# A change to a kernel

A Trainium2 kernel in Tile. Each change is traced through the code before it is run; then its result is given, and at the end why.

## The inputs

From the reference program:

~~~python
D_MODEL = 1024
BATCH = 1
SEQ = 1024
DEPTH = 1
DEC_BATCH = 8
DEC_SEQ = 4
PAST_LEN = 4096
PAGE_SIZE = 128
GDN_HEADS = 8
GDN_DK = 64
GDN_DV = 64
GDN_CONV = 4
GDN_CHUNK = 64
GDN_QK_DIM = GDN_HEADS * GDN_DK
GDN_V_DIM = GDN_HEADS * GDN_DV
GDN_CONV_DIM = 2 * GDN_QK_DIM + GDN_V_DIM
MLA_HEADS = 8
MLA_NOPE = 64
MLA_ROPE = 32
MLA_V = 64
MLA_KV_RANK = 128
MLA_Q_DIM = MLA_HEADS * (MLA_NOPE + MLA_ROPE)
ROPE_THETA = 10000.0
ATTN_Q_BLOCK = 128
MIX_WIDTH = GDN_V_DIM + MLA_HEADS * MLA_V
IN_SPLITS = (GDN_CONV_DIM, GDN_V_DIM, GDN_HEADS, GDN_HEADS, MLA_Q_DIM, MLA_KV_RANK, MLA_ROPE)
IN_DIM = sum(IN_SPLITS)
D_FF = 2816
N_MOD = 9
NORM_EPS = 1e-6
kernel_name = "hybrid_gdn_mla_macaron_adaln_step"
~~~

The reference program's inputs, by name, type and shape:

~~~text
x_prompt: float32 [1, 1024, 1024]
x_sample: float32 [8, 4, 1024]
cache_ckv: float32 [1, 320, 128, 128]
cache_krope: float32 [1, 320, 128, 32]
state_conv: float32 [1, 8, 3, 1536]
state_gdn: float32 [1, 8, 8, 64, 64]
page_table: int32 [8, 32]
c_prompt: float32 [1, 1024]
c_sample: float32 [8, 1024]
ada_w: float32 [1, 1024, 9216]
ada_b: float32 [1, 9216]
norm_ffn1: float32 [1, 1024]
ffn1_wi: float32 [1, 1024, 5632]
ffn1_wo: float32 [1, 2816, 1024]
norm_mix: float32 [1, 1024]
w_in: float32 [1, 1024, 2992]
gdn_conv_w: float32 [1, 4, 1536]
gdn_a_log: float32 [1, 8]
gdn_dt_bias: float32 [1, 8]
gdn_norm: float32 [1, 64]
mla_qn_norm: float32 [1, 64]
mla_qr_norm: float32 [1, 32]
mla_ckv_norm: float32 [1, 128]
mla_kr_norm: float32 [1, 32]
mla_kn_norm: float32 [1, 64]
mla_w_uk: float32 [1, 128, 8, 64]
mla_w_uv: float32 [1, 128, 8, 64]
w_out: float32 [1, 1024, 1024]
norm_ffn2: float32 [1, 1024]
ffn2_wi: float32 [1, 1024, 5632]
ffn2_wo: float32 [1, 2816, 1024]
~~~

## The kernel

This version passes the check below. Parts that the changes do not touch are left out, as marked.

~~~python
from contextlib import ExitStack
import numpy as np
import concourse.bass as bass
import concourse.tile as tile
from concourse import mybir
F32 = mybir.dt.float32
F32R = mybir.dt.float32r
I32 = mybir.dt.int32
AF = mybir.ActivationFunctionType
ALU = mybir.AluOpType
AX = mybir.AxisListType
PSUM = bass.MemoryType.PSUM
DRAM = bass.MemoryType.DRAM
P = 128
D = 1024
KT = D // P
NP = 1024
NSEQ = 8
NQ = 4
NS = NSEQ * NQ
NT = NP + NS
NB = 3
BW = NT // NB
NTL = 9
NMOD = 9
NROW = 1 + NSEQ
EPS = 1e-6
H = 8
PAST = 4096
CH = 2
ORDER = "k0 k1 m0 m1 m2 k2 k3 c0 I0 m3 m4 m5 F0 q0 q1 q2 q3 v0 v1 v2 v3 z0 z1 z2 z3"
PSQ = 3
# ... lines 33 to 38 stand in the diff
class Banks:
    def __init__(self, **pools):
        self.pools = pools
    def tile(self, shape, dtype, tag, name):
        return self.pools[tag].tile(shape, dtype, tag=tag, name=name)
class Kernel:
    def __init__(self, tc, ins, outs, dbg=None):
        self.tc, self.nc, self.i, self.o = tc, tc.nc, ins, outs
# ... lines 47 to 50 left out
    def pool(self, name, **kw):
        return self.ctx.enter_context(self.tc.tile_pool(reuse_waits="tile", name=name, **kw))
    def split(self, raw, shape, lo_eng=None):
# ... lines 54 to 56 left out
        nc.scalar.copy(hi, raw)
# ... lines 58 to 61 left out
    def load_cols(self, w, c0, n):
        raw = self.wraw.tile([P, KT, P], F32, tag="wraw", name="wraw")
        self.nc.sync.dma_start(out=raw[:, :, :n], in_=w[:, c0:c0 + n].rearrange("(k p) c -> p k c", p=P))
        return raw
    def load_rows(self, w, r0):
        raw = self.wraw.tile([P, D], F32, tag="wraw", name="wraw")
        self.nc.sync.dma_start(out=raw, in_=w[r0:r0 + P, :])
        return raw
    def mm3(self, out, whi, wlo, ahi, alo, first, last):
# ... lines 71 to 73 left out
        nc.tensor.matmul(out, wlo, ahi, start=False, stop=last)
# ... lines 75 to 86 left out
    def weights(self):
        e = ExitStack()
        self.wraw = e.enter_context(self.tc.tile_pool(reuse_waits="tile", name="wraw", bufs=3))
        self.wsp = e.enter_context(self.tc.tile_pool(reuse_waits="tile", name="wsp", bufs=1))
        return e
    def residents(self):
        e = ExitStack()
        xp = e.enter_context(self.tc.tile_pool(reuse_waits="tile", name="xp", bufs=1, side="right"))
# ... lines 95 to 97 left out
        return tp.tile(shape, F32, tag="r", name=name, bufs=self.rbufs)
    def segs(self, c0, n):
        out, at = [], c0
        while at < c0 + n:
            b = at // BW
            m = min((b + 1) * BW, c0 + n) - at
            out.append((b, at - b * BW, m, at - c0))
# ... lines 105 to 152 left out
    def ada(self, m0, nm, tp, ps, tag, bufs=0):
# ... lines 154 to 156 left out
        for j in range(2 * nm):
            c0 = m0 * D + j * 512
            for kp in range(4):
                raw = (tp.tile([P, 2, 512], F32, tag="adaw", name="adaw", bufs=bufs) if bufs
                       else self.wraw.tile([P, 2, 512], F32, tag="wraw", name="adaw"))
                nc.sync.dma_start(out=raw, in_=w[kp * 256:(kp + 1) * 256, c0:c0 + 512].rearrange("(k p) c -> p k c", p=P))
# ... lines 163 to 168 left out
        nc.scalar.copy(row[:np_], acc[:np_])
# ... lines 170 to 173 left out
        for j in range(2 * nm):
            m, k0 = m0 + j // 2, (j % 2) * 4
            nc.vector.tensor_tensor(out=self.modT[:, m, k0:k0 + 4, :], in0=pt[:, :, j, 0:NROW],
                                    in1=bias[:, m, k0:k0 + 4].unsqueeze(2).to_broadcast([P, 4, NROW]), op=ALU.add)
        for m in range(m0, m0 + nm):
# ... lines 179 to 188 left out
    def norm(self, mscale, mshift, tp, ps, between=None):
        nc = self.nc
        W = BW // 4
        ss = ps.tile([P, 512], F32, tag="C", name="ss")
# ... lines 193 to 211 left out
        for b in range(NB):
            x = self.xb[b]
            rb = ps.tile([P, 512], F32, tag="B" if b == 2 else "C", name="rb")
# ... lines 215 to 219 left out
            if n < BW:
# ... lines 221 to 226 left out
                nc.scalar.copy(hi[:, :, n:], t)
                nc.vector.tensor_tensor(out=lo[:, :, n:], in0=t, in1=f(hi[:, :, n:]), op=ALU.subtract)
            for k in range(KT):
# ... lines 230 to 233 left out
                if k in LOP:
                    nc.scalar.activation(t[:, :n], t[:, :n], AF.Identity, bias=sh)
                    nc.scalar.copy(hi[:, k, :n], t[:, :n])
# ... lines 237 to 241 left out
    def residual(self, b, d, m, ps, tp):
        nc = self.nc
        x = self.xb[b]
        n = BW if b < NB - 1 else BW - NS
        nc.vector.scalar_tensor_tensor(out=x[:, d, :n], in0=ps[:, :n], scalar=self.modT[:, m, d, 0:1], in1=x[:, d, :n],
                                       op0=ALU.mult, op1=ALU.add)
        if n < BW:
            t = tp.tile([P, NS], F32, tag="rt", name="rt", bufs=2)
# ... lines 250 to 256 stand in the diff
        def up(ff):
            gw = self.split(self.load_cols(wi, ff * P, P), (KT, P))
            uw = self.split(self.load_cols(wi, F + ff * P, P), (KT, P))
            res = []
            for b in range(NB):
                pg = ps.tile([P, 2, 512], F32, tag="A", name="pg")
                for g, (whi, wlo) in enumerate((gw, uw)):
                    for k in range(KT):
                        self.mm3(pg[:, g, :BW], whi[:, k, :], wlo[:, k, :], self.hhi[b][:, k, :], self.hlo[b][:, k, :], k == 0, k == KT - 1)
                    if g == 0:
                        hook(3.5)
                s = tp.tile([P, BW], F32, tag="fs", name="fs", bufs=2)
                nc.scalar.activation(s, pg[:, 0, :BW], AF.Silu)
                a = tp.tile([P, BW], F32, tag="fa", name="fa", bufs=2)
                nc.vector.tensor_tensor(out=a, in0=s, in1=pg[:, 1, :BW], op=ALU.mult)
                hl = tp.tile([P, 2, BW], F32R, tag="a", name="ahl", bufs=8)
                nc.scalar.copy(hl[:, 0], a)
                nc.vector.tensor_tensor(out=hl[:, 1], in0=a, in1=f(hl[:, 0]), op=ALU.subtract)
# ... lines 275 to 281 stand in the diff
                    po = ps.tile([P, 512], F32, tag="B", name="po")
                    for n, (ff, act) in enumerate(chunk):
                        self.mm3(po[:, :BW], ws[n][0][:, d * P:(d + 1) * P], ws[n][1][:, d * P:(d + 1) * P],
# ... lines 285 to 291 stand in the diff
        for c in chunks:
            cur = []
            for n, ff in enumerate(c):
                cur.append((ff, up(ff)))
# ... lines 296 to 305 stand in the diff
                for k in range(4):
                    nc.tensor.transpose(pt[:n, k, :], self.xb[b][:, 4 * g + k, cb:cb + n], self.ident)
                nc.vector.tensor_copy(yt[:n, 512 * g:512 * g + 512], pt[:n].rearrange("p a b -> p (a b)"))
            for r, m, p, t0 in parts:
                nc.sync.dma_start(out=self.rows_of(self.o["y_prompt"], self.o["y_sample"], p, t0, m), in_=yt[r:r + m])
    def key_tables(self, tp, ps, tag):
        nc, i = self.nc, self.i
# ... lines 313 to 331 left out
    def split_small(self, src, name, tmp, pool):
        nc = self.nc
        raw = tmp([P, 512], "sraw")
# ... lines 335 to 343 left out
    def proj_weights(self, eng=None):
# ... lines 345 to 347 left out
        m = sum(n for _, n in pieces)
        raw = self.wraw.tile([P, KT, P], F32, tag="wraw", name="wraw")
        at = 0
        for c0, n in pieces:
            nc.sync.dma_start(out=raw[:, :, at:at + n], in_=w[:, c0:c0 + n].rearrange("(k p) c -> p k c", p=P))
# ... lines 353 to 355 left out
        nc.scalar.copy(hi[:, :, :m], raw[:, :, :m])
        (eng or nc.gpsimd).tensor_tensor(out=lo[:, :, :m], in0=raw[:, :, :m], in1=f(hi[:, :, :m]), op=ALU.subtract)
        return hi, lo, m
    def proj(self, evac, ps, post=None):
        self.waiting.append((evac, post))
# ... lines 361 to 363 left out
        while self.worder and len(self.wready) < 3:
            self.wready.append(self.proj_weights())
        for b in range(NB):
            for (evac, post), (hi, lo, m) in zip(self.waiting, self.wready):
# ... lines 368 to 371 left out
                if b == NB - 1 and post is not None:
                    (self.active if n == 1 else self.held).append(post)
                if n == 1:
                    self.hook()
        del self.wready[:n]
        self.waiting = []
    def hook(self):
        done = object()
        for g in list(self.active):
            if next(g, done) is done:
                self.active.remove(g)
    def to_row(self, row):
        def evac(b, pp, m):
            self.nc.scalar.copy(row[:m, b * BW:(b + 1) * BW], pp[:m, :BW])
        return evac
    def to_tokens(self, row, m, ps, sink):
        nc = self.nc
        for t0, n, sz in ((0, 4, P), (4, 4, P), (8, 1, NS)):
            pt = ps.tile([P, 4, P], F32, tag="B", name="ptk")
            for t in range(n):
                c0 = (t0 + t) * P
                nc.tensor.transpose(pt[:sz, t, :m], row[:m, c0:c0 + sz], self.ident[:m, :m])
            sink(t0, n, sz, pt)
    def rsqrt(self, y, v, t):
        nc = self.nc
        nc.vector.tensor_scalar(y.bitcast(I32), v.bitcast(I32), -0.5, float(0x5f3759df), ALU.mult, ALU.add)
        for _ in range(3):
# ... lines 399 to 401 left out
    def pow_rs(self, out, ss, n, scale, tp, post=None, bufs=2):
# ... lines 403 to 412 left out
    def mixer_consts(self, mp, tp, ps):
# ... lines 414 to 418 left out
        self.convw = mp.tile([P, 4, 12], F32, name="convw")
        nc.vector.tensor_copy(self.convw, pt[:, 0, 0:48].rearrange("p (j m) -> p j m", m=12))
        st = tp.tile([24, 1536], F32, tag="stc", name="stc")
        nc.scalar.dma_start(out=st, in_=i["state_conv"][0].rearrange("s j c -> (s j) c"))
        self.stT = mp.tile([P, 12, 24], F32, name="stT")
        pt = ps.tile([P, 512], F32, tag="B", name="pt")
        for m in range(12):
# ... lines 426 to 431 stand in the diff
            setattr(self, nm, t)
        self.cpsel = mp.tile([P, 2, P], F32, name="cpsel")
        nc.vector.memset(self.cpsel, 0.0)
        for cp in range(2):
            nc.vector.memset(self.cpsel[cp * 64:cp * 64 + 64, cp, :], 1.0)
        self.g_q = mp.tile([P, 96], F32, name="g_q")
        for n, nm, d in ((0, "mla_qn_norm", 64), (64, "mla_qr_norm", 32)):
            nc.scalar.dma_start(out=self.g_q[:, n:n + d], in_=i[nm][0].rearrange("(o n) -> o n", o=1).to_broadcast([P, d]))
        self.g_ckv = self.bcast_load(mp, i["mla_ckv_norm"][0], P, "g_ckv")
        self.g_kr = self.bcast_load(mp, i["mla_kr_norm"][0], 32, "g_kr")
        self.g_kn = self.bcast_load(mp, i["mla_kn_norm"][0], 64, "g_kn")
        self.g_alog = self.bcast_load(mp, i["gdn_a_log"][0], H, "g_alog")
        self.g_dt = self.bcast_load(mp, i["gdn_dt_bias"][0], H, "g_dt")
    def gates(self, row, mp, tp, ps):
        nc = self.nc
        tb = mp.tile([P, NTL, 48], F32, name="tb")
# ... lines 448 to 453 left out
        sh = [P, NTL, H]
        new = lambda name: mp.tile(sh, F32, name=name)
# ... lines 456 to 478 left out
        al = mp.tile([P, H], F32, name="al")
# ... lines 480 to 488 left out
        self.gc = mp.tile([P, 8, H], F32, name="gc")
# ... lines 490 to 492 left out
        self.egc = mp.tile([P, 8, H], F32, name="egc")
# ... lines 494 to 496 left out
        self.ekd = mp.tile([P, 8, H], F32, name="ekd")
        nc.scalar.activation(self.ekd.rearrange("p t h -> p (t h)"), kd, AF.Exp)
        self.begc = mp.tile([P, 8, H], F32, name="begc")
        nc.vector.tensor_tensor(out=self.begc, in0=self.egc, in1=self.beta[:, 0:8, :], op=ALU.mult)
        self.eglS = mp.tile([P, 8, 2, 4], F32, name="eglS")
# ... lines 502 to 505 left out
        pb = ps.tile([P, 512], F32, tag="B", name="pb")
        bt = self.beta[:, 0:8, :].rearrange("p t h -> p (t h)")
        for cp in range(2):
            q = slice(cp * 64, cp * 64 + 64)
            nc.tensor.matmul(pb[q, 0:64], bt[q, :], self.ident[q, q], start=True, stop=True)
        nc.vector.tensor_copy(self.bi, pb[:, 0:64])
        nc.vector.tensor_copy(self.betaK, self.beta[:, 0:8, :])
        self.alpha = mp.tile([NS, H], F32, name="alpha")
# ... lines 514 to 516 left out
    def decay(self, m, mp, tp, ps):
# ... lines 518 to 542 left out
    def conv(self, m, tp, ps, post):
        nc = self.nc
        W = NP + 3 + 7 * NSEQ
        raw = self.r(tp, [P, W], "raw")
        sraw = raw[:, NP + 3:].rearrange("p (s r) -> p s r", r=7)
        def evac(b, pp, mm):
            n = BW if b < NB - 1 else BW - NS
            nc.scalar.copy(raw[:, 3 + b * BW:3 + b * BW + n], pp[:, :n])
            if n < BW:
                nc.scalar.copy(sraw[:, :, 3:7], pp[:, n:BW].rearrange("p (s q) -> p s q", q=NQ))
        self.proj(evac, ps, post(raw))
    def taps(self, m, raw, tp):
# ... lines 555 to 562 stand in the diff
        n = W - 3
        nc.scalar.activation(y[:, :n], raw[:, 0:n], AF.Copy, scale=self.convw[:, 0, m:m + 1])
        for j in range(1, 4):
            nc.vector.scalar_tensor_tensor(out=y[:, :n], in0=raw[:, j:j + n], scalar=self.convw[:, j, m:m + 1], in1=y[:, :n],
                                           op0=ALU.mult, op1=ALU.add)
        nc.scalar.activation(raw[:, :NP], y[:, :NP], AF.Silu)
        nc.scalar.activation(raw[:, NP:NT].rearrange("p (s q) -> p s q", q=NQ), y[:, NP + 3:W].rearrange("p (s r) -> p s r", r=7)[:, :, 0:4], AF.Silu)
        return raw, y
    def tok_l2(self, yt, post, tp, ps):
        nc = self.nc
        tok = self.r(tp, [P, NTL, 2, 64], "tok")
        ss = tp.tile([P, NTL * 2], F32, tag="tss", name="tss", bufs=2)
        nc.gpsimd.memset(ss[:, 16:18], 1.0)
        def sink(t0, n, sz, pt):
# ... lines 577 to 580 left out
            nc.scalar.copy(tok[:sz, t0:t0 + n].rearrange("p t r d -> p t (r d)"), pv)
        self.to_tokens(yt, P, ps, sink)
        rs = tp.tile([P, NTL * 2], F32, tag="trs", name="trs", bufs=2)
        self.pow_rs(rs, ss, NTL * 2, 1.0, tp, post)
# ... lines 585 to 594 left out
    def channels(self, tok, ps, out):
        nc = self.nc
        for g in range(2):
# ... lines 598 to 600 left out
            nc.scalar.copy(out[:, 512 * g:512 * (g + 1)], pt)
    def pair_products(self, lT, rT, dm, ps):
        nc = self.nc
        for r in range(2):
            pk = ps.tile([P, 8, 64], F32, tag="B", name="pk")
            q = slice(r * 64, r * 64 + 64)
            for t in range(8):
                for cp in range(2):
                    c0 = t * P + cp * 64
                    nc.tensor.matmul(pk[cp * 64:cp * 64 + 64, t, :], lT[q, c0:c0 + 64], rT[q, c0:c0 + 64], start=True, stop=True)
# ... lines 611 to 616 left out
    def dram(self):
        dp = self.pool("dram", bufs=1, space=DRAM)
# ... lines 619 to 622 left out
        self.qr_d = t("qr_d", [NTL, P, 768])
        self.v_d = t("v_d", [8, P, 512])
        self.a_d = t("a_d", [P, 8, H, 64])
        self.t_d = t("t_d", [P, 2, 32, 32])
        self.tn_d = t("tn_d", [P, 32, 32])
        self.smp_d = t("smp_d", [3, NQ, NSEQ, 512])
        self.smps_d = t("smps_d", [2, NQ, NSEQ, H])
        self.smpo_d = t("smpo_d", [NQ, NSEQ, 512])
        self.z_d = t("z_d", [4, P, NT])
# ... lines 632 to 646 stand in the diff
        dm = self.load_dm(m, tp)
        yield
        a = self.pair_products(kT, kT, dm, ps)
# ... lines 650 to 663 stand in the diff
        self.nc.sync.dma_start(out=kT, in_=self.kT_d[m])
        dm = self.load_dm(m, tp)
        yield
        self.channels(qd, ps, yt)
        self.nc.sync.dma_start(out=self.qd_d[m], in_=yt[:, :NP])
        yield
        self.to_dram(self.qk_d, m, self.pair_products(kT, qT, dm, ps))
    def load_dm(self, m, tp):
        dm = self.r(tp, [P, 8, 2, 64], "dml")
        self.nc.sync.dma_start(out=dm.rearrange("p t r i -> p (t r i)"), in_=self.dm_d[m])
        return dm
# ... lines 675 to 681 stand in the diff
                for r in range(2):
                    nc.vector.tensor_tensor(out=tok[:, t0:t0 + n, r, :], in0=pt[:, 0:n, r * 64:r * 64 + 64],
                                            in1=self.beta[:, t0:t0 + n, 2 * m + r].unsqueeze(2).to_broadcast([P, n, 64]), op=ALU.mult)
            else:
                nc.vector.tensor_copy(tok[:sz, 8].rearrange("p r d -> p (r d)"), pt[:sz, 0, :])
        self.to_tokens(yt, P, ps, sink)
        self.to_dram(self.vb_d, m, tok[:, 0:8])
        self.smp_out(2, m, tok)
    def invert(self, tp, rp):
        nc = self.nc
        M = tp.tile([P, 2, 32, 32], F32, name="M")
        low = self.r(rp, [P, 32, 32], "low")
        nc.sync.dma_start(out=low.rearrange("p a b -> p (a b)"), in_=self.i["k_low"].to_broadcast([P, 1024]))
        for b in range(2):
            for cp in range(2):
                r = cp * 64 + b * 32
                with nc.allow_non_contiguous_dma(reason="rows of 32 words"):
                    nc.sync.dma_start(out=M[cp * 64:cp * 64 + 64, b], in_=self.a_d[r:r + 32, :, :, b * 32:b * 32 + 32].rearrange("j t h i -> (t h) j i"))
        yield
        nc.gpsimd.tensor_tensor(out=M, in0=M, in1=self.bi.rearrange("p (b i) -> p b i", b=2).unsqueeze(2).to_broadcast([P, 2, 32, 32]), op=ALU.mult)
        yield
        yield
        for b in range(2):
            nc.gpsimd.memset(M[:, b].rearrange("p c i -> p (c i)")[:, 0::33], 1.0)
        for j in range(31):
            n, w = 31 - j, j + 1
            sh = [P, 2, n, w]
            t = tp.tile([P, 2 * n * w], F32, tag="inv", name="inv", bufs=1)
            tv = t.rearrange("p (b i c) -> p b i c", b=2, c=w)
            nc.vector.tensor_tensor(out=tv, in0=M[:, :, j, 0:w].unsqueeze(2).to_broadcast(sh), in1=M[:, :, j, j + 1:].unsqueeze(3).to_broadcast(sh), op=ALU.mult)
            nc.vector.tensor_tensor(out=M[:, :, j + 1:, 0:w], in0=M[:, :, j + 1:, 0:w], in1=tv, op=ALU.subtract)
            yield
        for b in range(2):
            X = self.r(rp, [P, 32, 32], "X")
            nc.gpsimd.tensor_tensor(out=X, in0=M[:, b].rearrange("p i c -> p c i"), in1=low.rearrange("p i c -> p c i"), op=ALU.mult)
            nc.sync.dma_start(out=self.t_d[:, b], in_=X)
            yield
        X = self.r(rp, [P, 32, 32], "X")
        nc.gpsimd.tensor_tensor(out=X, in0=M[:, 0], in1=low, op=ALU.mult)
        nc.sync.dma_start(out=self.tn_d, in_=X)
        yield
    def rope(self, r, n, out, tp, t0=0):
# ... lines 724 to 754 left out
        self.proj(self.to_row(row), ps, self.mla_q_post(m, row, tp, ps))
    def mla_q_post(self, m, row, tp, ps):
        nc = self.nc
        yield
        tok = self.r(tp, [P, NTL, P], "mqt")
        def sink(t0, n, sz, pt):
            nc.scalar.copy(tok[:sz, t0:t0 + n, :], pt[:sz, 0:n, :])
        self.to_tokens(row, P, ps, sink)
        nc.sync.dma_start(out=self.qr_d[0:8, :, m * P:(m + 1) * P].rearrange("t p c -> p t c"), in_=tok[:, 0:8])
        nc.sync.dma_start(out=self.qr_d[8, :NS, m * P:(m + 1) * P], in_=tok[:NS, 8])
    def mla_q_finish(self, t, rp, tp):
        nc = self.nc
        sz = P if t < 8 else NS
        q = self.r(rp, [P, 1, H, 96], "mq")
        if sz < P:
            nc.vector.memset(q, 0.0)
        qf = q.rearrange("p t h d -> p (t h d)")
        nc.sync.dma_start(out=qf[:sz], in_=self.qr_d[t, :sz])
        sq = self.r(rp, [P, H, 96], "mqs")
        nc.scalar.activation(sq, q[:, 0], AF.Square)
        ss = tp.tile([P, 3, 2, H], F32, tag="hs2", name="hs2", bufs=2)
        for n, (d0, d1) in enumerate(((0, 64), (64, 96))):
            nc.vector.tensor_reduce(out=ss[:, 0, n], in_=sq[:, :, d0:d1], axis=AX.X, op=ALU.add)
            nc.vector.tensor_scalar(ss[:, 0, n], ss[:, 0, n], 1.0 / (d1 - d0), EPS, ALU.mult, ALU.add)
        yield
        self.rsqrt(*(ss[:, n].rearrange("p a h -> p (a h)") for n in (1, 0, 2)))
        for n, (d0, d1) in enumerate(((0, 64), (64, 96))):
            nc.vector.tensor_tensor(out=q[:, 0, :, d0:d1], in0=q[:, 0, :, d0:d1], in1=ss[:, 1, n].unsqueeze(2).to_broadcast([P, H, d1 - d0]), op=ALU.mult)
        nc.gpsimd.tensor_tensor(out=q[:, 0], in0=q[:, 0], in1=self.g_q.unsqueeze(1).to_broadcast([P, H, 96]), op=ALU.mult)
        yield
        self.rope(q[:, :, :, 64:96], H, q[:, :, :, 64:96], tp, t)
        if sz == P:
            nc.sync.dma_start(out=self.qc_d[t], in_=qf)
        else:
            nc.gpsimd.tensor_copy(self.qs, q[:NS, 0])
        yield
    def mla_c(self, tp, mp, ps, rp):
        nc, o = self.nc, self.o
        row = self.r(rp, [P, NT], "ckr")
        self.proj(self.to_row(row), ps, self.mla_c_post(row, tp, mp, ps, rp))
    def mla_c_post(self, row, tp, mp, ps, rp):
        nc, o = self.nc, self.o
        yield
        c = self.r(rp, [P, NTL, 1, P], "ctok")
        nc.vector.memset(c[:, 8], 0.0)
        def sink(t0, n, sz, pt):
            nc.scalar.copy(c[:sz, t0:t0 + n, 0, :], pt[:sz, 0:n, :])
# ... lines 802 to 810 left out
        for t0, n, sz in ((0, 4, P), (4, 4, P), (8, 1, NS)):
# ... lines 812 to 815 left out
            nc.scalar.copy(self.cTh[:, t0 * P:t0 * P + w], pt[:, :w])
            nc.vector.tensor_tensor(out=self.cTl[:, t0 * P:t0 * P + w], in0=pt[:, :w], in1=f(self.cTh[:, t0 * P:t0 * P + w]), op=ALU.subtract)
            if t0 == 8:
                nc.scalar.copy(self.csT, pt[:, :NS])
# ... lines 820 to 822 left out
        self.kr = mp.tile([P, NTL, 1, 32], F32, name="kr")
# ... lines 824 to 828 left out
        for t in range(NTL):
# ... lines 830 to 841 left out
            if sz < P:
                nc.gpsimd.tensor_copy(self.rsn, rs[:NS])
                continue
# ... lines 845 to 847 left out
            nc.scalar.copy(v, pv)
# ... lines 849 to 852 left out
            nc.gpsimd.tensor_copy(kc[:, :, 64:96], self.kr[:, t, :, :].to_broadcast([P, H, 32]))
            nc.sync.dma_start(out=self.kc_d[t], in_=kc.rearrange("p h d -> p (h d)"))
    def proj_z(self, m, tp, ps):
        nc = self.nc
        zt = self.r(tp, [P, NT], "zt")
        self.proj(lambda b, pp, mm: nc.scalar.activation(zt[:, b * BW:(b + 1) * BW], pp[:, :BW], AF.Silu), ps)
        nc.sync.dma_start(out=self.z_d[m], in_=zt)
    def mixer_start(self):
        self.rbufs = 9
        self.wready, self.active, self.held = [], [], []
        self.waiting, self.together_n = [], 3
        first = {"k": 512, "q": 0, "v": 1024, "c": 2832, "m": 2064, "z": 1536}
        self.worder = [[(2048, 16), (2960, 32)]] + [[(first[t[0]] + int(t[1]) * P, P)] for t in ORDER.split() if t[0] in first]
        while len(self.wready) < 3:
            self.wready.append(self.proj_weights(WENG and self.nc.vector))
    def mixer_in(self):
        nc, tc = self.nc, self.tc
        order = ORDER.split()
        c = self.keep
        self.eglK = c.tile([P, 17, 4], F32, name="eglK")
        self.bi = c.tile([P, 64], F32, name="bi")
        self.betaK = c.tile([P, 8, H], F32, name="betaK")
        self.qs = c.tile([NS, H, 96], F32, name="qs")
        self.cs = c.tile([NS, P], F32, name="cs")
# ... lines 877 to 883 stand in the diff
                if t[0] == "k":
                    self.conv(4 + m, tp, ps, lambda raw: self.gdn_k(m, raw, tp, ps))
                elif t[0] == "q":
                    self.conv(m, tp, ps, lambda raw: self.gdn_q(m, raw, tp, ps))
                elif t[0] == "v":
                    self.conv(8 + m, tp, ps, lambda raw: self.gdn_v(m, raw, tp, ps))
                elif t[0] == "c":
                    self.mla_c(ml, mp, ps, tp)
                elif t[0] == "m":
                    self.mla_q(m, tp, ps)
                elif t[0] == "z":
                    self.proj_z(m, tp, ps)
                elif t[0] == "I":
                    self.active.append(self.invert(ml, tp))
                elif t[0] == "F":
                    self.active.append(self.in_turn([self.mla_q_finish(t, tp, ml) for t in range(NTL)]))
            with tc.tile_pool(reuse_waits="tile", name="tw0", bufs=1) as t0:
                row = self.r(tp, [P, NT], "bakr")
                self.proj(self.to_row(row), ps)
                start(order.pop(0), None)
                start(order.pop(0), None)
                self.mixer_consts(mp, t0, ps)
                self.active.append(self.in_turn([self.gates(row, mp, t0, ps)] + [self.decay(m, mp, tp, ps) for m in range(2)]))
                while order[0][0] == "m":
                    start(order.pop(0), None)
                while self.active:
                    self.hook()
            self.active = [self.in_turn([self.decay(m, mp, tp, ps) for m in range(2, 4)])] + self.held
            with tc.tile_pool(reuse_waits="tile", name="ml", bufs=1) as ml:
                self.wuv = self.split_small(self.i["mla_w_uv"][0].rearrange("r h d -> r (h d)"), "wuv", lambda s, nm: self.r(tp, s, nm), ml)
                for t in order:
# ... lines 915 to 918 left out
                        self.conv(m, tp, ps, lambda raw: self.gdn_q(m, raw, tp, ps))
                    elif t[0] == "v":
                        self.conv(8 + m, tp, ps, lambda raw: self.gdn_v(m, raw, tp, ps))
                    elif t[0] == "c":
                        self.mla_c(ml, mp, ps, tp)
                    elif t[0] == "m":
                        self.mla_q(m, tp, ps)
                    elif t[0] == "z":
                        self.proj_z(m, tp, ps)
                    elif t[0] == "I":
                        self.active.append(self.invert(ml, tp))
                    elif t[0] == "S":
                        self.active.append(self.gdn_sample(tp))
                    elif t[0] == "F":
                        self.active.append(self.in_turn([self.mla_q_finish(t, tp, ml) for t in range(NTL)]))
                nc.vector.tensor_copy(self.eglK[0:64, 0:16, :], self.eglS[0:64].rearrange("p t c q -> p (t c) q"))
                nc.vector.tensor_copy(self.eglK[64:P, 1:17, :], self.eglS[64:P].rearrange("p t c q -> p (t c) q"))
                while self.active:
                    self.hook()
                for g in range(3):
                    pt = ps.tile([P, 4, P], F32, tag="B", name="pnc")
                    for m in range(4):
                        nc.tensor.transpose(pt[:27, m, :], self.ncv[:, 4 * g + m, :], self.ident)
                    nv = self.r(tp, [27, 512], "ncvo")
                    nc.vector.tensor_copy(nv, pt[:27].rearrange("p m c -> p (m c)"))
# ... lines 944 to 949 stand in the diff
    def mix_tiles(self):
        self.mix = [self.hp.tile([P, KT, BW], F32, tag=f"hi{b}", name=f"mix{b}") for b in range(NB)]
    def mix_at(self, k, rows, c0, n):
        return [(self.mix[b][rows, k, cb:cb + m], off, m) for b, cb, m, off in self.segs(c0, n)]
    def mix_split(self, b, tp):
        nc = self.nc
        m = self.mix[b]
# ... lines 957 to 961 left out
        for k in range(0, KT, 2):
            nc.scalar.copy(hi[:, k:k + 2], m[:, k:k + 2])
            nc.vector.tensor_tensor(out=lo[:, k:k + 2], in0=m[:, k:k + 2], in1=f(hi[:, k:k + 2]), op=ALU.subtract)
        return hi, lo
    def gdn_out(self, o, sz, c0, tp, ps, tag):
# ... lines 967 to 981 left out
        nc.sync.dma_start(out=zt[:, :, :sz], in_=self.z_d[:, :, c0:c0 + sz].rearrange("m p c -> p m c"))
        for v, off, n in self.mix_at(slice(0, 4), slice(0, P), c0, sz):
            nc.vector.scalar_tensor_tensor(out=v, in0=pt[:, :, off:off + n], scalar=self.g_gdn, in1=zt[:, :, off:off + n], op0=ALU.mult, op1=ALU.mult)
    def scan_gen(self, tp, ps, tag):
        nc = self.nc
        S = tp.tile([P, 4, 64], F32, tag="S", name="S0", bufs=2)
# ... lines 988 to 990 left out
        def prep(T):
# ... lines 992 to 995 left out
            us = tp.tile([P, H, 32], F32, tag="sU", name="sU", bufs=1)
# ... lines 997 to 1006 left out
            for cp in range(2):
# ... lines 1008 to 1011 left out
                nc.vector.scalar_tensor_tensor(out=us[r1], in0=pU[r1], scalar=-1.0, in1=self.betaK[r1, T, :].unsqueeze(2).to_broadcast([32, H, 32]), op0=ALU.mult, op1=ALU.mult)
                for h in range(H):
                    nc.tensor.matmul(pV[r0, h, :], us[r1, h, :], tt[r1, h, 32:64], start=True, stop=True)
                nc.scalar.copy(tt[r0, :, 32:64], pV[r0])
# ... lines 1016 to 1021 left out
            for cp in range(2):
# ... lines 1023 to 1025 left out
                nc.scalar.copy(d["w"][:, cp], pw)
# ... lines 1027 to 1030 left out
            for cp in range(2):
                for hp in range(2):
# ... lines 1033 to 1035 left out
                    nc.scalar.copy(st[s][half(cp)], pu[half(cp)].rearrange("p (q r) d -> p q r d", r=2)[:, :, hp, :])
# ... lines 1037 to 1039 left out
        for s in range(17):
# ... lines 1041 to 1053 left out
            last = S
            S = tp.tile([P, 4, 64], F32, tag="S", name="S", bufs=2)
            srows = allp or half(act[0][0])
            if not allp:
                other = half(1 - act[0][0])
                nc.vector.tensor_copy(S[other], last[other])
            nc.vector.tensor_tensor(out=S[srows], in0=last[srows], in1=self.eglK[srows, s, :].unsqueeze(2).to_broadcast([srows.stop - srows.start, 4, 64]), op=ALU.mult)
# ... lines 1061 to 1068 left out
            for hp, n in act:
                d, cp = ds[n // 2], n % 2
                for q in range(4):
                    nc.tensor.matmul(po[half(cp), q, :], d["qd"][half(hp), q, cp * 64:cp * 64 + 64], last[half(hp), q, :], start=True, stop=True)
            for hp, n in act:
                nc.scalar.copy(ds[n // 2]["o"][half(n % 2), :, hp, :], po[half(n % 2)])
# ... lines 1075 to 1090 left out
    def gdn_sample(self, tp, ps, tag):
# ... lines 1092 to 1110 left out
        def sums(out):
            n = 32
            while n > 1:
# ... lines 1114 to 1118 left out
        for t in range(NQ):
# ... lines 1120 to 1125 left out
            yield from sums(vp)
# ... lines 1127 to 1135 left out
            yield from sums(o[:, t, :])
# ... lines 1137 to 1144 left out
    def mla_prompt_gen(self, tp, ps):
# ... lines 1146 to 1156 left out
        for r in range(2):
            for g in range(2):
                cs = slice(512 * g, 512 * g + 512)
                nc.scalar.copy(qk[r]["khi"][96:104, cs], one[96:104])
                nc.scalar.copy(qk[r]["klo"][96:104, cs], zero[96:104])
# ... lines 1162 to 1164 left out
        def prep(h):
# ... lines 1166 to 1174 left out
            for n in ("q", "k"):
                hi, lo = T[n + "hi"], T[n + "lo"]
                for g in range(2):
# ... lines 1178 to 1181 left out
                    nc.scalar.copy(hi[:96, cs], pt[:96])
# ... lines 1183 to 1185 left out
            for qi in range(8):
                qc = slice(qi * P, qi * P + P)
                for c in range(0, qi + 1, 4):
# ... lines 1189 to 1196 left out
                    if qi == 5 and c == 0:
                        nc.scalar.copy(vhi[:, :, o], v)
# ... lines 1199 to 1203 left out
            for g in range(2):
# ... lines 1205 to 1208 left out
                nc.scalar.copy(T["qhi"][96:104, cs], t[96:104])
                nc.vector.tensor_tensor(out=T["qlo"][96:104, cs], in0=t[96:104], in1=f(T["qhi"][96:104, cs]), op=ALU.subtract)
            yield
        late, done, pas = [], [], {}
        def pv(h, qc, k, off, hi, lo):
            vhi, vlo = va[h % 2]
            if k == 0:
                pas[h, qc] = ps.tile([P, 512], F32, tag="V", name="pa")
            last = k == ORDER[qc][-1]
            self.mm3(pas[h, qc][:, off:], vhi[:, k], vlo[:, k], hi[:, off:], lo[:, off:], k == 0, last)
            if last:
                raw = tp.tile([P, 512], F32, tag="rc", name="rc", bufs=2)
                nc.scalar.copy(raw, pas.pop((h, qc)))
                done.append([2, h, qc, raw])
        def finish(h, qc, raw):
# ... lines 1224 to 1229 left out
            pb = ps.tile([P, 512], F32, tag="B", name="pb")
            for t in range(4):
                nc.tensor.matmul(pb[rows, t * P:t * P + P], rl[:, t:t + 1].to_broadcast([P, 64]), self.ident, start=True, stop=True)
            for v, o, n in self.mix_at(4 + h // 2, rows, qc * 512, 512):
                nc.vector.tensor_tensor(out=v, in0=pb[rows, o:o + n], in1=raw[rows, o:o + n], op=ALU.mult)
        def behind(lag):
            if len(late) > lag:
                pv(*late.pop(0))
            for d in list(done):
                d[0] -= 1
                if d[0] < 0:
                    finish(*d[1:])
                    done.remove(d)
        ORDER = ((0, 3, 2, 1), (0, 7, 6, 5, 1, 2, 3, 4))
        def products(h):
            T = qk[h % 2]
            for qc in range(2):
                for k in ORDER[qc]:
# ... lines 1248 to 1258 left out
                    nc.scalar.copy(hi[:, off:], pf[:, off:])
                    nc.gpsimd.tensor_tensor(out=lo[:, off:], in0=pf[:, off:], in1=f(hi[:, off:]), op=ALU.subtract)
                    late.append((h, qc, k, off, hi, lo))
                    behind(2)
                    yield
        for _ in prep(0):
            yield
        for h in range(H):
            nxt = prep(h + 1) if h + 1 < H else iter(())
            for _ in products(h):
                for _ in range(2):
                    next(nxt, None)
                yield
            for _ in nxt:
                yield
        while late or done:
            behind(0)
            yield
    def sample_gen(self, tp, ps):
# ... lines 1278 to 1280 left out
        B = lambda shape, name: ps.tile(shape, F32, tag="B", name=name)
# ... lines 1282 to 1288 left out
        def fetch():
# ... lines 1290 to 1292 left out
            if c % 2 == 0:
                krs.append(T([P, 16, 32], "krh", tag="krh", bufs=3))
            pieces.append(T([P, 8 * P], "ck", tag="ck", bufs=NBUF))
# ... lines 1296 to 1310 left out
        for g in range(2):
            pt = B([P, 512], "pwk")
            for h in range(4):
                c0 = (4 * g + h) * 64
                nc.tensor.transpose(pt[:64, h * P:(h + 1) * P], wuk[:, c0:c0 + 64], self.ident)
            nc.vector.tensor_copy(wukT[:, 4 * g:4 * g + 4, :], pt[:64].rearrange("p (h r) -> p h r", h=4))
            yield
        pa = B([P, H, NSEQ, NQ], "pqa")
        for h in range(H):
            nc.tensor.matmul(pa[:, h].rearrange("p s q -> p (s q)"), wukT[:, h, :], qsT[0:64, h, :], start=True, stop=True)
        qah, qal = (tp.tile([P, NSEQ, H, NQ], F32R, name=n) for n in ("qah", "qal"))
        qabs = T([P, NSEQ, H, NQ], "qabs", tag="sc", bufs=1)
        nc.vector.tensor_copy(qabs, pa.rearrange("p h s q -> p s h q"))
# ... lines 1324 to 1366 left out
        for _ in range(NBUF):
# ... lines 1368 to 1371 left out
        def half(s, g, pS, ss):
# ... lines 1373 to 1377 left out
            nc.scalar.copy(rx.rearrange("p j (a q) -> p (j a) q", q=NQ), rs.unsqueeze(2).to_broadcast([P, P, NQ]))
# ... lines 1379 to 1383 left out
            nc.scalar.copy(kT, pK)
# ... lines 1385 to 1391 left out
            nc.scalar.copy(sc, pR)
# ... lines 1393 to 1398 left out
            if g == 1:
                yield from soft(s)
        def soft(s):
# ... lines 1402 to 1410 left out
            for g in range(2):
# ... lines 1412 to 1414 left out
                nc.scalar.copy(pr[:, g].rearrange("p j m a -> p (j m a)"), pt)
# ... lines 1416 to 1424 left out
            for _ in range(4):
# ... lines 1426 to 1431 left out
        prev = None
        for n in range(8 * NSEQ + 1):
            cur = None
            if n < 8 * NSEQ:
                while len(pieces) <= n // 4 * 2 + 1:
# ... lines 1437 to 1444 left out
                nc.scalar.copy(hi, pt)
# ... lines 1446 to 1449 left out
            if prev is not None:
                pn, phi, plo = prev
# ... lines 1452 to 1468 left out
                if m == 3:
                    beside.append(half(s, g, pS, ss))
            prev = cur
        while beside:
# ... lines 1473 to 1525 left out
    def together(self, gens, filler):
        gens = [[0.0, *g] for g in gens]
        fill = [0.0, *filler]
        while gens:
            for g in [fill] + gens:
                g[0] += g[2]
                while g[0] >= 1:
# ... lines 1533 to 1536 left out
    def mixer_heads(self):
        nc, tc, i = self.nc, self.tc, self.i
        self.mix_tiles()
        with tc.tile_pool(reuse_waits="tile", name="mc", bufs=1) as mc:
# ... lines 1541 to 1554 left out
            with tc.tile_pool(reuse_waits="tile", name="sq", bufs=1, side="right") as sq, tc.tile_pool(reuse_waits="tile", name="psq", bufs=PSQ, space=PSUM) as pq:
                smp = self.sample_gen(sq, pq)
                with tc.tile_pool(reuse_waits="tile", name="mpp", bufs=1) as mp, tc.tile_pool(reuse_waits="tile", name="psm", bufs=1, space=PSUM) as ps:
                    with tc.manual_schedule(engines={mybir.EngineType.Pool}):
                        self.together([(self.mla_prompt_gen(mp, ps), 1)], (smp, RATIO[0]))
                with tc.tile_pool(reuse_waits="tile", name="sc", bufs=1) as sp, tc.tile_pool(reuse_waits="tile", name="pss", bufs=7 - PSQ, space=PSUM) as ps:
                    with tc.manual_schedule(engines={mybir.EngineType.Pool}):
                        self.together([(self.scan_gen(sp, ps, "S"), 1), (self.gdn_sample(sp, ps, "S"), RATIO[2])], (smp, RATIO[1]))
                    for _ in smp:
                        pass
    def mixer_out(self, tp, ps, after):
        wo = self.i["w_out"][0]
# ... lines 1567 to 1572 left out
        load = lambda d: self.split(self.load_cols(wo, d * P, P), (KT, P))
# ... lines 1574 to 1581 left out
        after()
def _consts():
# ... lines 1584 to 1595 left out
    d["k_rope"] = e(np.concatenate([np.cos(ang), np.sin(ang)], 1).reshape(NTL, P, 32).transpose(1, 0, 2))
    return d
def body(tc, ins, outs):
    k = Kernel(tc, ins, outs)
    nc = tc.nc
    with k.ctx:
        k.setup()
        k.dram()
        def run(gen):
            for _ in gen:
                pass
        with k.weights():
            with k.residents():
                with tc.tile_pool(reuse_waits="tile", name="ps1", bufs=2, space=PSUM) as ps, \
                        tc.tile_pool(reuse_waits="tile", name="tn", bufs=1, side="right") as tn:
                    with tc.tile_pool(reuse_waits="tile", name="t0", bufs=1) as tp:
                        def modulation():
                            k.key_tables(tp, ps, "C")
                            run(k.ada(0, 2, tp, ps, "C", 7))
                        k.load_x(ps, "C")
                        k.small_vectors(tp, ps, "C")
                        k.norm(1, 0, tn, ps, modulation)
                    with tc.tile_pool(reuse_waits="tile", name="t1", bufs=1) as tp, tc.tile_pool(reuse_waits="tile", name="tk", bufs=1) as tk:
                        def background():
                            yield from k.ada(2, 1, tk, ps, "C")
                            for m in (3, 5, 7):
                                yield from k.ada(m, 2, tk, ps, "C")
                        bg, credit = background(), [0.0]
                        def hook(us):
                            credit[0] += us
                            while credit[0] > 0:
                                next(bg, None)
                                credit[0] -= 1.85
                        def after():
                            run(bg)
# ... lines 1631 to 1637 stand in the diff
        k.mixer_heads()
        with k.weights(), k.residents():
            for b in range(NB):
# ... lines 1641 to 1647 stand in the diff
        "norm_ffn2", "ffn2_wi", "ffn2_wo"]
_OUTS = {"y_prompt": (1, NP, D), "y_sample": (NSEQ, NQ, D), "new_ckv_prompt": (1, 1, NP, P), "new_krope_prompt": (1, 1, NP, 32),
         "new_conv_prompt": (1, 1, 3, 1536), "new_gdn_prompt": (1, 1, H, 64, 64), "new_ckv_sample": (1, NSEQ, NQ, P),
         "new_krope_sample": (1, NSEQ, NQ, 32), "new_conv_sample": (1, NSEQ, 3, 1536), "new_gdn_sample": (1, NSEQ, H, 64, 64)}
def kernel(**inputs):
    import concourse.bacc as bacc
    from concourse.bass_utils import run_bass_kernel_spmd
    nc = bacc.Bacc("TRN2", target_bir_lowering=False, num_devices=1)
    arrays, ins, outs = {}, {}, {}
    given = {n: np.ascontiguousarray(inputs[n]) for n in _INS}
    given.update(_consts())
    for n, a in given.items():
        arrays[n] = a
        ins[n] = nc.dram_tensor(n, a.shape, mybir.dt.from_np(a.dtype), kind="ExternalInput").ap()
    for n, shape in _OUTS.items():
        outs[n] = nc.dram_tensor(n, shape, F32, kind="ExternalOutput").ap()
    with tile.TileContext(nc) as tc:
        body(tc, ins, outs)
    r = run_bass_kernel_spmd(nc, [arrays], core_ids=[0])
    return tuple(r.results[0][n] for n in _OUTS)
~~~

## The check

Each version is built for the chip and then run in the instruction-level simulator with its race detector on. The run must end, and the outputs must be finite and agree with the reference within bounds. A version can fail by a data race, a semaphore race, a deadlock, NaN or inf, wrong values, a read of memory that it has not written, or a refusal by the build. The simulator fills memory that was never written with NaN and refuses most reads of bytes that still belong to an earlier tile. Tile gives a tile its slot at its first write; tiles of one tag take their slots in the order in which the code first writes them, while other ready work may be reordered; a deadlock over slots is found when the kernel is built. The race detector takes semaphore waits and drains, with what follows from them, as order. Queue order serves between TensorE's matmuls and transposes, except in the row-tile case below; on another engine it does not order a compute instruction's write after an earlier compute instruction's read, whatever the distance. It also counts as data races, when nothing orders them, two engines on one PSUM bank and 32-partition quadrant, reads included; two matmuls from different row tiles of one tiling mode into one bank and quadrant; and two Pool instructions in which different Q7 cores both read or both write the same 16 partitions, the cores being counted from each operand's start partition. A wait on an engine's compute instruction covers its earlier compute instructions. Most reads of SBUF or PSUM bytes last written under another tensor's name are refused, padding included.

## Change 1, to the kernel above

~~~diff
--- before.py
+++ after.py
@@ -33,6 +33,7 @@
 ADDP = 2
 WENG = 0
 LOP = (1, 3, 5, 7)
+LAG = (1, 2, 1)
 RATIO = (1.2, 6.0, 1.2)
 def f(ap):
     return ap.bitcast(F32)
@@ -250,7 +251,7 @@
             nc.vector.tensor_tensor(out=t.rearrange("p (s q) -> p s q", q=NQ), in0=ps[:, n:BW].rearrange("p (s q) -> p s q", q=NQ),
                                     in1=self.modT[:, m, d, 1:].unsqueeze(2).to_broadcast([P, NSEQ, NQ]), op=ALU.mult)
             nc.vector.tensor_tensor(out=x[:, d, n:], in0=x[:, d, n:], in1=t, op=ALU.add)
-    def ffn(self, wi, wo, mgate, tp, ps, after, hook=lambda us: None):
+    def ffn(self, wi, wo, mgate, tp, ps, hook=lambda us: None, after=None, each=None):
         nc = self.nc
         nf = wo.shape[0] // P
         F = wo.shape[0]
@@ -275,7 +276,7 @@
                 res.append(hl)
                 hook(3.5)
             return res
-        def down(chunk, after=None):
+        def down(chunk, last=False):
             ws = [self.split(self.load_rows(wo, ff * P), (D,)) for ff, _ in chunk]
             for b in range(NB):
                 for d in range(KT):
@@ -285,7 +286,9 @@
                                  act[b][:, 0], act[b][:, 1], n == 0, n == len(chunk) - 1)
                     self.residual(b, d, mgate, po, tp)
                     hook(0.45 * len(chunk))
-            if after:
+                if last and each:
+                    each(b)
+            if last and after:
                 after()
         chunks = [list(range(c, min(c + CH, nf))) for c in range(0, nf, CH)]
         prev = None
@@ -296,10 +299,12 @@
                 if n == 0 and prev is not None:
                     down(prev)
             prev = cur
-        down(prev, after)
-    def store_y(self, tp, ps, tag):
+        down(prev, True)
+    def store_y(self, ps, tag, block):
         nc = self.nc
         for b, cb, n, parts in self.tok_tiles():
+            if b != block:
+                continue
             yt = self.wraw.tile([P, D], F32, tag="wraw", name="yt")
             for g in range(2):
                 pt = ps.tile([P, 4, P], F32, tag=tag, name="pt")
@@ -426,6 +431,8 @@
             nc.tensor.transpose(pt[:, m * 24:(m + 1) * 24], st[:, m * P:(m + 1) * P], self.ident[:24, :24])
         nc.vector.tensor_copy(self.stT, pt[:, 0:288].rearrange("p (m r) -> p m r", r=24))
         self.ncv = mp.tile([P, 12, 27], F32, name="ncv")
+        self.zero3 = mp.tile([P, 3], F32, name="zero3")
+        nc.vector.memset(self.zero3, 0.0)
         for nm, shape in (("k_lcum", [P, P]), ("k_ball", [P, P]), ("k_lm", [P, 64]), ("k_rope", [P, NTL, 32])):
             t = mp.tile(shape, F32, name=nm)
             nc.scalar.dma_start(out=t, in_=i[nm])
@@ -555,8 +562,8 @@
         nc = self.nc
         W = NP + 3 + 7 * NSEQ
         sraw = raw[:, NP + 3:].rearrange("p (s r) -> p s r", r=7)
-        nc.gpsimd.memset(raw[:, 0:3], 0.0)
-        nc.gpsimd.tensor_copy(sraw[:, :, 0:3], self.stT[:, m, :].rearrange("p (s j) -> p s j", j=3))
+        nc.scalar.copy(raw[:, 0:3], self.zero3)
+        nc.scalar.copy(sraw[:, :, 0:3], self.stT[:, m, :].rearrange("p (s j) -> p s j", j=3))
         nc.gpsimd.tensor_copy(self.ncv[:, m, 0:3], raw[:, NP:NP + 3])
         nc.gpsimd.tensor_copy(self.ncv[:, m, 3:27].rearrange("p (s j) -> p s j", j=3), sraw[:, :, 4:7])
         y = self.r(tp, [P, NTL * P], "cy")
@@ -632,15 +639,15 @@
         self.qc_d, self.kc_d = (t(n, [8, P, 768]) for n in ("qc_d", "kc_d"))
     def gdn_k(self, m, raw, tp, ps):
         yt, y = self.taps(4 + m, raw, tp)
-        yield
+        yield from self.wait(LAG[0])
         l2 = self.tok_l2(yt, None, tp, ps)
         tok = next(l2)
-        yield
+        yield from self.wait(LAG[1])
         next(l2, None)
         self.to_dram(self.kbe_d, m, self.scaled(tok, self.begc, m, y))
         self.to_dram(self.kd_d, m, self.scaled(tok, self.ekd, m, yt))
         self.smp_out(1, m, tok)
-        yield
+        yield from self.wait(LAG[2])
         kT = self.r(tp, [P, NP], "kT")
         self.channels(tok, ps, kT)
         self.nc.sync.dma_start(out=self.kT_d[m], in_=kT)
@@ -650,14 +657,14 @@
         self.nc.sync.dma_start(out=self.a_d[:, :, 2 * m:2 * m + 2, :], in_=a)
     def gdn_q(self, m, raw, tp, ps):
         yt, y = self.taps(m, raw, tp)
-        yield
+        yield from self.wait(LAG[0])
         l2 = self.tok_l2(yt, 64 ** -0.5, tp, ps)
         tok = next(l2)
-        yield
+        yield from self.wait(LAG[1])
         next(l2, None)
         self.smp_out(0, m, tok)
         qd = self.scaled(tok, self.egc, m, y)
-        yield
+        yield from self.wait(LAG[2])
         qT = self.r(tp, [P, NP], "qT")
         self.channels(tok, ps, qT)
         kT = self.r(tp, [P, NP], "kT")
@@ -675,7 +682,7 @@
     def gdn_v(self, m, raw, tp, ps):
         nc = self.nc
         yt, y = self.taps(8 + m, raw, tp)
-        yield
+        yield from self.wait(LAG[0])
         tok = y.rearrange("p (t r d) -> p t r d", r=2, d=64)
         def sink(t0, n, sz, pt):
             if t0 < 8:
@@ -877,7 +884,7 @@
         self.krs = c.tile([NS, 32], F32, name="krs")
         self.csT = c.tile([P, NS], F32, name="csT")
         self.rsn = c.tile([NS, H], F32, name="rsn")
-        with tc.tile_pool(reuse_waits="tile", name="pswb", bufs=4, space=PSUM) as pb, tc.tile_pool(reuse_waits="tile", name="pswa", bufs=4, space=PSUM) as pa, tc.tile_pool(reuse_waits="tile", name="mw", bufs=1) as mp, tc.tile_pool(reuse_waits="tile", name="tw", bufs=1) as tp:
+        with tc.tile_pool(reuse_waits="tile", name="pswa", bufs=4, space=PSUM) as pa, tc.tile_pool(reuse_waits="tile", name="pswb", bufs=4, space=PSUM) as pb, tc.tile_pool(reuse_waits="tile", name="mw", bufs=1) as mp, tc.tile_pool(reuse_waits="tile", name="tw", bufs=1) as tp:
             ps = Banks(A=pa, B=pb)
             def start(t, ml):
                 m = int(t[1])
@@ -944,6 +951,9 @@
                     cs = slice(512 * g, 512 * g + 512)
                     nc.sync.dma_start(out=self.o["new_conv_prompt"][0, 0][:, cs], in_=nv[0:3])
                     nc.sync.dma_start(out=self.o["new_conv_sample"][0].rearrange("s j c -> (s j) c")[:, cs], in_=nv[3:27])
+    def wait(self, n):
+        for _ in range(n):
+            yield
     def in_turn(self, gens):
         for g in gens:
             yield from g
@@ -1631,7 +1641,7 @@
                             k.norm(4, 3, tn, ps, k.mixer_start)
                             for b in range(NB):
                                 nc.sync.dma_start(out=k.x_d[b], in_=k.xb[b].rearrange("p k t -> p (k t)"))
-                        k.ffn(ins["ffn1_wi"][0], ins["ffn1_wo"][0], 2, tp, ps, after, hook)
+                        k.ffn(ins["ffn1_wi"][0], ins["ffn1_wo"][0], 2, tp, ps, hook, after)
             k.keep = k.ctx.enter_context(tc.tile_pool(reuse_waits="tile", name="keep", bufs=1, side="right"))
             with tc.manual_schedule(engines={mybir.EngineType.Pool}):
                 k.mixer_in()
@@ -1641,7 +1651,7 @@
                 nc.sync.dma_start(out=k.xb[b].rearrange("p k t -> p (k t)"), in_=k.x_d[b])
             with tc.tile_pool(reuse_waits="tile", name="ps2", bufs=2, space=PSUM) as ps, tc.tile_pool(reuse_waits="tile", name="t2", bufs=1) as tp:
                 k.mixer_out(tp, ps, lambda: k.norm(7, 6, tp, ps))
-                k.ffn(ins["ffn2_wi"][0], ins["ffn2_wo"][0], 8, tp, ps, lambda: k.store_y(tp, ps, "C"))
+                k.ffn(ins["ffn2_wi"][0], ins["ffn2_wo"][0], 8, tp, ps, each=lambda b: k.store_y(ps, "C", b))
 _INS = ["x_prompt", "x_sample", "cache_ckv", "cache_krope", "state_conv", "state_gdn", "page_table", "c_prompt", "c_sample",
         "ada_w", "ada_b", "norm_ffn1", "ffn1_wi", "ffn1_wo", "norm_mix", "w_in", "gdn_conv_w", "gdn_a_log", "gdn_dt_bias", "gdn_norm",
         "mla_qn_norm", "mla_qr_norm", "mla_ckv_norm", "mla_kr_norm", "mla_kn_norm", "mla_w_uk", "mla_w_uv", "w_out",
~~~

### Trace

1. The hunks, in the diff's order.
 - `LAG = (1, 2, 1)`: a host constant.
 - `ffn` signature: `hook` now precedes `after`, which becomes optional, and `each` is new.
 - `down(chunk, last=False)`: calls `each(b)` per block and `after()` at the end.
 - `down(prev, True)`, and `store_y(ps, tag, block)`, which filters `tok_tiles()` by block; tags "wraw" and the PSUM tag passed in.
 - `mixer_consts`: new tile `zero3` [P, 3] F32 in `mp`, with a Vector memset.
 - `taps`: two Pool writes of `raw` become ScalarE copies.
 - `gdn_k`, `gdn_q`, `gdn_v`: `yield` becomes `yield from self.wait(LAG[..])`; this moves the life of tiles of tag "r".
 - `mixer_in`: the PSUM pools `pswa` and `pswb` open in the other order.
 - `wait` helper, and the two call sites of `ffn`.

2. Call binding. The first call is `k.ffn(wi, wo, 2, tp, ps, hook, after)`: positions six and seven are now `hook` and `after`, which matches. The second passes `each=lambda b: k.store_y(ps, "C", b)`; its `hook` falls back to the do-nothing lambda and `after` is None. `if last and after` is then false. In earlier calls `down(prev)` has `last=False`. No name is left unbound.

3. Does `each(b)` run before block b is final? It is indented under `for b` and after `for d in range(KT)`, so all eight `self.residual(b, d, ...)` calls of the last chunk have been traced. For b=0, `store_y` reads `self.xb[0][:, 4 * g + k, cb:cb + n]` for g=0,1 and k=0..3, thus rows 0..7. Trip b=1 then writes `xb[1]`, a separate list entry; b=2 is the last and includes the 32 sample columns written by the branch `n < BW`. Every tile of `tok_tiles()` has some block b, and the three calls cover 0, 1 and 2, so no output row is lost provided b stays in that range, as its use as an index of `xb` shows. Tile tracks residual write to transpose read. The values close.

4. Can the interleaved stores starve "wraw" (3 slots) or PSUM? `ws` is made ahead of the b loop by `load_rows` and `split`; the matmuls read the split tiles `ws[n][0]` and `ws[n][1]`, and the raw tile's readers are in `split`. Hence its slot is freed without any later `yt`. Each `yt` is freed by its own DMA. In PSUM, "pg" is [P, 2, 512] fp32, two banks times 2 bufs = 4; "B" takes 2 and "C" 2: 8 banks as before. `pt` is [P, 4, P], one bank. Transposes for tag "C" and matmuls for "B" are in different banks, since two live tiles never share one. No cycle appears: a `pt` is freed by its Vector copy, which needs only a `yt`.

5. `zero3`: who writes it before it is read? `nc.vector.memset(self.zero3, 0.0)` stands in `mixer_consts`. The first `taps` runs from a conv generator. `bakr`, k0 and k1 go together (`together_n, 3`), so their posts go to `self.held`, and `held` joins `active` only after `mixer_consts` has run. A generator body does not start before `next`. Its name and pool `mp` stay open through the z trips. Size is 12 bytes a partition before padding; growth is small.

6. The ScalarE copies. `raw[:, 0:3]` takes [P, 3] from [P, 3]. `sraw[:, :, 0:3]` is [P, 8, 3], and `stT[:, m, :]` of 24 columns viewed as (s j) is also [P, 8, 3]. Both sides are SBUF F32, legal for ScalarE. Do they collide with `evac`? `evac` writes columns 3..1026 and `sraw[:, :, 3:7]`; the new copies write 0..2 and rows 0..2 of each 7. W = 1024 + 3 + 56 = 1083 columns, all inside the tile and all written before `raw[:, 0:n]` is read. The Trainium skill warns (the VectorE page, for a ScalarE accumulator too) that queue order alone does not make a read after write safe on one engine; here Tile derives the waits from the accesses, and no instruction bypasses it. The following Pool copies into `ncv` read columns written by `evac` and remain unchanged. Removing Pool work from the manually ordered Pool queue removes waits there rather than adding any.

7. PSUM pool order. Both pools hold 4 bufs; "A" and "B" still go through `Banks(A=pa, B=pb)`, so only the bank numbers swap. `with` closes in reverse of opening, still nested. The earlier `ps1` pool closes before `mixer_in`. This closes on shapes.

8. Slots of tag "r", `rbufs = 9`. Do longer lives make a cycle? `hook()` runs three times per single projection (n == 1), at b = 0, 1, 2. For `gdn_q` of trip P the stages now fall at: `taps` at P/h2, `tok` at P+1/h0, nothing at h1, `scaled` at h2, `qT`, `kT`, `dm` at P+2/h0, the rest at P+2/h1. Before, the third stage was at P+1/h1 and `qT` at P+1/h2.

9. Count at P+2/h0 with `invert` holding `low` and `mla_q_finish` holding `mq`: `low`, `mq`, raw_P (yt), y_P (qd), tok_P, raw1, y1, raw2 make 8. `qT` is the ninth. `channels(tok, ps, qT)` frees tok_P, so `kT` fits. `dm` is then a tenth, and `tok` of trip P+1 an eleventh. So `dm` must await a release; which one, and does it need `dm` or a later "r" tile?

10. y_P and raw_P end with `self.channels(qd, ps, yt)` and the DMA to `qd_d`. Those read `qd` and write `yt`; neither takes an "r" slot nor reads `dm`. They stand later in the code, but other ready work may be reordered ahead. Their PSUM `pt` is of tag "B", after three `ptk` tiles of trip P+1's `to_tokens`, which wait on `tok` to be emptied. With 4 "B" slots, three are held and the fourth serves both `pt` of `channels` in turn, each freed by `nc.scalar.copy(out[...], pt)`. Then yt and qd free, and `dm` and `tok` get slots. The margin is one bank, yet the chain runs.

11. Pool order in that window: `invert`'s `X` tiles take "r" slots on Pool, but after 34 resumes. Started ahead of m3, it has 9 hooks by m5, 21 by q3 and 33 by v3; `X` therefore falls in the z trips, when the q tiles have drained. `memset(ss[:, 16:18])` needs a small tag of 2, freed by its own chain.

12. The k phase: k0 and k1 in lockstep give raw, y and tok each (6), then raw and y of k2 (8), then raw of k3 (9), plus whatever `decay` holds. `decay`'s body and `scaled` are left out. `scaled` is given `y` and `yt` as destinations, so those release on outgoing DMAs without a later slot, as far as printed lines go. `gdn_v` has LAG[0] = 1, the same as one `yield`. The final `while self.active` drains all generators.

13. Weighing: no race, wrong index or unwritten read was found. The riskiest new access is `dm` (and the following `tok`) under nine "r" slots; `self.channels(qd, ps, yt)` closes it, since it frees two slots without `dm`. The residual risk is a slot deadlock through the unseen `decay` or `scaled`. The forecast is a pass.

Verdict before the run: it passes the check (chance of passing: 80 in 100).

### Result

The version produced NaN or inf.

~~~text
NonfiniteError: a_d_80 has 16384 nan elements, 25%
~~~

## Trying a fix

`invert` reads `a_d` in blocks of 32 x 8 x 8 x 32 = 65536 elements. The 16384 NaN, 25%, are two of eight heads, one trip's `2 * m:2 * m + 2`: k3's, not yet written. Call k3's trip P. Its `taps` run at P/h2. With `LAG = (1, 2, 1)`, `tok` falls at P+1/h0, nothing at h1, `scaled` at h2, `kT` and `dm` at P+2/h0, and the `a_d` store at P+2/h1. I0 follows c0, so `invert` reads at P+2/h0. With plain yields the store also fell there, and k3 stood ahead in `active`. The extra wait in `gdn_k`, `self.wait(LAG[1])`, sets it off. A repair must put the reads behind that store in program order. Delaying `invert` by the added hook does so and keeps the new lags.

~~~diff
--- before.py
+++ after.py
@@ -697,4 +697,5 @@
     def invert(self, tp, rp):
         nc = self.nc
+        yield from self.wait(sum(LAG) - 3)
         M = tp.tile([P, 2, 32, 32], F32, name="M")
         low = self.r(rp, [P, 32, 32], "low")
~~~

`sum(LAG) - 3` is 1, so `invert` reads at P+2/h1, after k3, which precedes it in `active`; Tile then sees a read after a write. `low` is first written one hook later, and the `X` tiles move to resumes 36 to 38, inside the z trips. The unpatched slot order built, which speaks against a deadlock over nine "r" slots. The shifted order and a later fault hidden by the NaN remain the risks; a pass is likely. Chance of passing: 86 in 100.

The patched version passed the check.

The pass confirms that one more hook before `invert`'s reads cures the fault with `LAG` kept and no slot deadlock; it was not run on a chip. `invert` does its work one hook later. `sum(LAG) - 3` counts hooks and does not test the store, so list order is still the margin. `F0` relies on it too: its first `qr_d` read shares a pass with m5's store. It did not fail here and stays unmended.

## Why change 1 failed

Tile takes dependences from traced order. A load from `a_d` traced ahead of the store into the same bytes is not made to wait for it; the later store is ordered after the load instead. A chip would read stale DRAM and invert garbage for heads 6 and 7 (not run).

That the trips k3, c0 and m3 run three hooks each rests on how `proj` sets `n`, which stands in lines left out; the 25% of NaN and the pass of the patched version agree with it.

The trace in hindsight. Step 8's table is right as far as P+2/h0, but its "the rest at P+2/h1" is false for `gdn_q`: a further `yield` follows the DMA to `qd_d`, so the `qk_d` store falls at P+2/h2. The table was applied only to `gdn_q`, and only to count slots. Applied to `gdn_k` of k3, it gives the late hook of the `a_d` store. Step 11 placed `invert` "ahead of m3" and counted its resumes to the `X` tiles, but never asked what its first resume reads. The two places were on the page and were not set against each other. The printed `ORDER`, the DMAs at the head of `invert` and `for g in list(self.active)` would have shown it.

Step 12 passed over the k phase as a slot question and did not follow `a_d`. Step 13's "no race, wrong index or unwritten read was found" therefore missed one. The residual slot deadlock it named did not occur: the failing version was built and ran as far as the read, and the patched version keeps `LAG` and passes.

To carry over. When a change moves the yields of a generator that shares a hook loop, find the hook pass in which it writes each tile that another generator reads, and compare it with the pass in which that read is traced; within one pass, list order may be the only margin.
